# A change to a kernel

A Trainium2 kernel in Tile. Each change is traced through the code before it is run; then its result is given, and at the end why.

## The inputs

From the reference program:

~~~python
D_MODEL = 2048
BATCH = 1
SEQ = 256
DEPTH = 2
GRID_W = 64
CTX_LEN = 256
N_MIXERS = 3
EXPAND = 2
D_BRANCH = EXPAND * D_MODEL
FNET_GROUPS = 16
FNET_GROUP_DIM = D_BRANCH // FNET_GROUPS
ATTN_HEAD_DIM = 64
ATTN_Q_HEADS = D_BRANCH // ATTN_HEAD_DIM
ATTN_KV_HEADS = 8
ATTN_GROUP = ATTN_Q_HEADS // ATTN_KV_HEADS
WINDOW = 128
ATTN_BLOCK = 128
ROPE_BASE = 10000.0
GMLP_CHUNK = 128
GMLP_GROUPS = 16
GMLP_GROUP_DIM = D_BRANCH // GMLP_GROUPS
EPS = 1e-6
NEG_INF = -1e30
kernel_name = 'hybrid_fnet_swa_gmlp_prefix_dit'
_drawn_inputs = setup_inputs
def setup_inputs(seed: int = 0) -> dict:
    key = jax.random.key(seed)
    ks = jax.random.split(key, 18)
    n_of = [len(range(m, DEPTH, N_MIXERS)) for m in range(N_MIXERS)]
    kvw2 = 2 * ATTN_KV_HEADS * ATTN_HEAD_DIM
    def nrm(k, shape, s):
        return jax.random.normal(k, shape, jnp.float32) * s
    return {
        'x': nrm(ks[0], (BATCH, SEQ, D_MODEL), 1.0),
        'c': nrm(ks[1], (BATCH, D_MODEL), 1.0),
        'ctx': nrm(ks[2], (BATCH, CTX_LEN, D_MODEL), 1.0),
        'c_ctx': nrm(ks[3], (D_MODEL,), 1.0),
        'norm_g': 1.0 + nrm(ks[4], (DEPTH, D_MODEL), 0.02),
        'ada_w': nrm(ks[5], (DEPTH, D_MODEL, 3 * D_MODEL), 0.5 * D_MODEL ** -0.5),
        'ada_b': nrm(ks[6], (DEPTH, 3 * D_MODEL), 0.02),
        'w_out': nrm(ks[7], (DEPTH, D_BRANCH, D_MODEL), D_BRANCH ** -0.5),
        'fnet_w_in': nrm(ks[8], (n_of[0], D_MODEL, 2 * D_BRANCH), D_MODEL ** -0.5),
        'fnet_w_mix': nrm(ks[9], (n_of[0], FNET_GROUPS, FNET_GROUP_DIM, FNET_GROUP_DIM), FNET_GROUP_DIM ** -0.5),
        'attn_w_in': nrm(ks[10], (n_of[1], D_MODEL, 2 * D_BRANCH + kvw2), D_MODEL ** -0.5),
        'attn_sink': nrm(ks[11], (n_of[1], ATTN_Q_HEADS), 0.5),
        'gmlp_w_in': nrm(ks[12], (n_of[2], D_MODEL, 3 * D_BRANCH), D_MODEL ** -0.5),
        'gmlp_w_s': nrm(ks[13], (n_of[2], GMLP_GROUPS, GMLP_CHUNK, GMLP_CHUNK), GMLP_CHUNK ** -0.5),
        'gmlp_b_s': 1.0 + nrm(ks[14], (n_of[2], GMLP_GROUPS, GMLP_CHUNK), 0.02),
        'gmlp_ln_g': 1.0 + nrm(ks[15], (n_of[2], D_BRANCH), 0.02),
        'gmlp_ln_b': nrm(ks[16], (n_of[2], D_BRANCH), 0.02),
        'final_g': 1.0 + nrm(ks[17], (D_MODEL,), 0.02),
    }
def setup_inputs(seed=0):
    import zlib
    import numpy as np
    out = dict(_drawn_inputs(seed))
    spreads = {}
    factors = {'ctx': 4.084, 'norm_g': 8.0, 'ada_b': 4.499, 'attn_sink': 8.0, 'final_g': 2.823}
    for name, (base, spread) in spreads.items():
        noise = np.random.default_rng([zlib.crc32(name.encode()), seed]).standard_normal(out[name].shape)
        drawn = base * np.exp(spread * noise) if base else spread * noise
        out[name] = __import__('jax').numpy.asarray(drawn.astype(out[name].dtype))
    for name, factor in factors.items():
        out[name] = (out[name] * factor).astype(out[name].dtype)
    return out
~~~

## The kernel

This version passes the check below. Parts that the changes do not touch are left out, as marked.

~~~python
from contextlib import ExitStack, nullcontext
import numpy as np
import concourse.bass as bass
import concourse.tile as tile
from concourse import mybir
from concourse._compat import with_exitstack
from concourse.masks import make_identity
F32 = mybir.dt.float32
F32R = mybir.dt.float32r
AF = mybir.ActivationFunctionType
ALU = mybir.AluOpType
AX = mybir.AxisListType
P = 128
D = 2048
KT = D // P
DB = 4096
NB = DB // P
N = 256
# ... lines 19 to 23 left out
def tile_dit(ctx: ExitStack, tc: tile.TileContext, a: dict, out: bass.AP):
    nc = tc.nc
    V, S, PE, GP = nc.vector, nc.scalar, nc.tensor, nc.gpsimd
    const = ctx.enter_context(tc.tile_pool(name="const", bufs=1))
    rawp = ctx.enter_context(tc.tile_pool(name="raw", bufs=3))
    wsp = ctx.enter_context(tc.tile_pool(name="ws", bufs=6))
    actp = ctx.enter_context(tc.tile_pool(name="act", bufs=20))
    pp = ctx.enter_context(tc.tile_pool(name="ps", bufs=8, space=bass.MemoryType.PSUM))
    dram = ctx.enter_context(tc.tile_pool(name="dram", bufs=1, space=bass.MemoryType.DRAM))
    def psum():
        return pp.tile([P, 512], F32, tag="ps", name="ps")
    def raw(src, q=None):
        t = rawp.tile([P, D], F32, tag="raw", name="raw")
# ... lines 37 to 40 left out
    def act(dt=F32):
        return actp.tile([P, 512], dt, tag="act", name="act")
# ... lines 43 to 46 left out
    def split(h, l, src):
        S.copy(h, src)
        V.tensor_tensor(l, src, h.bitcast(F32), op=ALU.subtract)
# ... lines 50 to 59 left out
    def mm3(o, wh, wl, xh, xl, start, stop):
        PE.matmul(o, wh, xh, start=start, stop=False)
        PE.matmul(o, wh, xl, start=False, stop=False)
        return PE.matmul(o, wl, xh, start=False, stop=stop).ins
    epsd = const.tile([P, 1], F32, name="epsd")
    GP.memset(epsd, EPS)
    def root(r, v, t, src, bias=None, between=lambda: None):
# ... lines 67 to 71 left out
        V.tensor_tensor(t, r, r, op=ALU.mult)
        V.scalar_tensor_tensor(t, t, -0.5, v, op0=ALU.mult, op1=ALU.mult)
        return first, V.scalar_tensor_tensor(r, t, 1.5, r, op0=ALU.add, op1=ALU.mult).ins
# ... lines 75 to 140 left out
    sx = sta.enter_context(tc.tile_pool(name="sx", reuse_waits="tile", bufs=1))
    zd = [dram.tile([P, 512], F32, name=f"zd{b}") for b in range(NE)]
    wu0 = []
    with tc.tile_pool(name="st", reuse_waits="tile", bufs=1, side="right") as st, ExitStack() as sts:
# ... lines 145 to 156 left out
                t = rawp.tile([P, D], F32, tag="raw", name="raw")
# ... lines 158 to 177 left out
        for t in range(4):
            xn.append(sx.tile([P, D], F32, tag="xn", name="xn", bufs=4))
# ... lines 180 to 233 left out
        def turn_x(s, kps):
            o = {kp: psum() for kp in kps}
            for tt in range(2):
                for kp in kps:
                    for kk in range(2):
                        pe_end[0] = PE.transpose(o[kp][:, kk * N + tt * P : kk * N + (tt + 1) * P], xn[2 * s + tt][:, (2 * kp + kk) * P : (2 * kp + kk + 1) * P], ident).ins
            return o
        def copy_x(s, kp, o):
            xT[kp][s] = hxt() if kp < 4 else act()
            if kp % 2:
                S.copy(xT[kp][s], o)
# ... lines 245 to 250 left out
        def ada(*ns):
            with pinned():
                for n in ns:
# ... lines 254 to 258 left out
                    t = adat.pop(n)
                    for j in range(4):
                        pe_end[0] = PE.matmul(oa[which][j * 32 : (j + 1) * 32, :], c32[:, kg * 4 + j, :], t[:, j * 512 : (j + 1) * 512], start=kg == 0, stop=kg == 3).ins
                    if kg == 3:
                        rows.append((i, which, rows_of(which)))
        rows = []
        def rows_of(which):
            r = st.tile([P, 512], F32, tag="rows", name="rows")
            S.copy(r, oa.pop(which))
            return r
        def turn():
            i, which, r = rows.pop(0)
            o2 = psum()
            with pinned():
                for j in range(4):
                    pe_end[0] = PE.transpose(o2[:, j * P : (j + 1) * P], r[:, j * P : (j + 1) * P], ident).ins
            kq = slice(i * 4, i * 4 + 4)
            dst = gs0 if which else sh0
            mod = st.tile([P, 4, 2], F32, tag="mod", name="mod")
            V.tensor_reduce(mod, o2.rearrange("p (j r c) -> p j c r", j=4, r=4)[:, :, 0:2, :], axis=AX.X, op=ALU.add)
            V.tensor_tensor(dst[:, kq], mod, adab[:, 0, which, kq], op=ALU.add)
            if which:
                V.scalar_tensor_tensor(dst[:, kq], dst[:, kq], 1.0, ng[:, 0, kq], op0=ALU.add, op1=ALU.mult)
            else:
                V.tensor_scalar(sh16[:, kq], dst[:, kq], 16.0, None, op0=ALU.mult)
# ... lines 284 to 294 left out
        def z_split(i, t):
            h, l = ((wf if i % 2 else ws)(n, F32R) for n in ("wh", "wl"))
            split(h, l, t)
            return h, l
        def z_w(i, t, half):
            p = z_split(i, t[half])
            if half == 0:
                q = z_split(i, t[2])
                zb[i] = [tuple(x[:, b * 512 : (b + 1) * 512] for x in q) for b in range(NE - 4)]
            for j in (2 * half, 2 * half + 1):
# ... lines 305 to 311 left out
        def z_x(k):
            h, l = (ext(F32R), ext(F32R)) if k else (hxt(F32R), hxt(F32R))
            for s in range(2):
                q = slice(s * N, (s + 1) * N)
                t = xT[k // 2][s][:, (k % 2) * N : (k % 2 + 1) * N]
                V.scalar_tensor_tensor(t, t, gs0[:, k, s : s + 1], r_bc[:, q], op0=ALU.mult, op1=ALU.mult)
                S.activation(h[:, q], t, AF.Identity, bias=sh0[:, k, s : s + 1])
                z_l[k] = V.scalar_tensor_tensor(l[:, q], t, sh0[:, k, s : s + 1], h[:, q].bitcast(F32), op0=ALU.add, op1=ALU.subtract).ins
            zx[k] = (h, l)
        def z_step(k, bs=range(NE)):
            if not zo:
                zo.extend(psum() for _ in range(NE))
            with pinned():
                for b in bs:
                    pe_end[0] = mm3(zo[b], *zw[k][b], *zx[k], k == 0, k == KT - 1)
            if NE - 1 in bs:
                zx.pop(k)
        def hx_prep(k):
            i, kk = k // 2, k % 2
            h, l = h_tile(k), h_tile(k)
            for s in range(2):
                q = slice(s * N, (s + 1) * N)
                rw = rawx[i][s][:, kk * N : (kk + 1) * N]
                S.activation(h[:, q], rw, AF.Copy, scale=gs0[:, k, s : s + 1])
                V.scalar_tensor_tensor(l[:, q], rw, gs0[:, k, s : s + 1], h[:, q].bitcast(F32), op0=ALU.mult, op1=ALU.subtract)
            h, l = (x.rearrange("p (s j) -> p s j", s=2) for x in (h, l))
            with tc.issue_after(z_l[min(k + 1, k // 4 * 4 + 3)]):
                for s in range(2):
                    V.scalar_tensor_tensor(f0[:, k, s : s + 1], rawx[i][s][:, kk * N : kk * N + 1], gs0[:, k, s : s + 1], sh16[:, k, s : s + 1], op0=ALU.mult, op1=ALU.add)
                V.tensor_copy(h[:, :, 0], f0[:, k, :])
                V.tensor_tensor(l[:, :, 0], f0[:, k, :], h[:, :, 0].bitcast(F32), op=ALU.subtract)
            hx.append((h, l))
# ... lines 344 to 409 left out
        extp.append(sts.enter_context(tc.tile_pool(name="extp", reuse_waits="tile", bufs=10, side="right")))
        r3.append(sts.enter_context(tc.tile_pool(name="raw3", reuse_waits="tile", bufs=1, side="right")))
# ... lines 412 to 415 left out
        for i in range(4):
            for j in range(4):
# ... lines 418 to 436 left out
                if i == 2 and j == 2:
                    cst = wsp.tile([P, 4, P], F32, tag="ws", name="cst")
                    nc.gpsimd.dma_start(cst, a["cst"])
                    split(ch, cl, cst)
# ... lines 441 to 455 left out
    for i in range(2):
        t = act(F32R).rearrange("p (k c) -> p k c", c=64)
        split(t[:, :, 0:32], t[:, :, 32:64], wsr[:, i * 256 : (i + 1) * 256].rearrange("p (k c) -> p k c", c=32))
        sphl.append(t)
    ua = us.enter_context(tc.tile_pool(name="ua", reuse_waits="tile", bufs=2))
    def load_m(g):
# ... lines 462 to 466 left out
        V.tensor_tensor(mt[:, 0], m[:, 0], m[:, 1], op=ALU.add)
        V.tensor_tensor(mt[:, 1], m[:, 0], m[:, 1], op=ALU.subtract)
        split(mh, lr, mt)
        o = psum()
        mm3(o[:, 0:GD], ch[:, 0, :], cl[:, 0, :], mh[:, 0, :], lr[:, 0, :], True, False)
        PE.matmul(o[:, 0:GD], ch[:, 2, :], mh[:, 1, :], start=False, stop=False)
        PE.matmul(o[:, 0:GD], ch[:, 2, :], lr[:, 1, :], start=False, stop=True)
        mm3(o[:, GD : 2 * GD], ch[:, 1, :], cl[:, 1, :], mh[:, 1, :], lr[:, 1, :], True, True)
        o2 = psum()
        PE.matmul(o2[0:96, 0:GD], ch[:, 3, 0:96], mh[:, 0, :], start=True, stop=False)
        PE.matmul(o2[0:96, 0:GD], ch[:, 3, 0:96], lr[:, 0, :], start=False, stop=True)
        pqh = ua.tile([P, 512], F32R, tag="pqh", name="pqh")
        pql = ua.tile([P, 512], F32R, tag="pql", name="pql")
        split(pqh, pql, o)
        sp = ua.tile([96, GD], F32R, tag="sp", name="sp")
        S.activation(sp, o2[0:96, 0:GD], AF.Copy, scale=mk[:, g : g + 1])
        V.scalar_tensor_tensor(sp[64:96, :], o2[64:96, 0:GD], mk[64:96, g : g + 1], sp[64:96, :].bitcast(F32), op0=ALU.mult, op1=ALU.subtract)
        return pqh, pql, sp
    parts = (("m", 128, 256), ("p", 0, 130))
    fd = [dram.tile([P, 512], F32, name=f"fd{b}") for b in range(NB)]
    rawu = us.enter_context(tc.tile_pool(name="rawu", reuse_waits="tile", bufs=1))
    up = us.enter_context(tc.tile_pool(name="up", reuse_waits="tile", bufs=2))
    asp = up.tile([96, 2, 130], F32R, name="asp", bufs=1)
    for g in range(G):
        w = load_u(g) if g else wu0
        if g == 0:
            am = []
            for i in range(2):
                mh = up.tile([P, 2, P], F32R, name=f"mh{i}", bufs=1)
                ml = up.tile([P, 2, P], F32R, name=f"ml{i}", bufs=1)
                for z in (mh, ml):
                    for s in range(2):
                        S.activation(z[:, s], ident, AF.Copy, scale=0.0)
                am.append((mh, ml))
# ... lines 501 to 503 left out
        def part(xs, ks=range(KT)):
            for nm, c0, c1 in xs:
                if nm not in oa:
                    oa[nm] = psum()[0:127, 0 : 2 * (c1 - c0)].rearrange("p (s j) -> p s j", s=2)
            for k in ks:
                for nm, c0, c1 in xs:
                    wh, wl = w[k // 8][nm]
                    h, l = hx[k]
                    mm3(oa[nm], wh[:, k % 8, :], wl[:, k % 8, :], h[:, :, c0:c1], l[:, :, c0:c1], k == 0, k == KT - 1)
        if g < G - 1:
            part(parts[:1])
        else:
            mix()
            part(parts)
        if g == 0:
            o2 = psum()[0:64, 0:260].rearrange("p (s j) -> p s j", s=2)
            for k in range(KT):
                for x_ in hx[k]:
                    sp_end = PE.matmul(o2, sphl[k // 8][:, k % 8], x_[:, :, 0:130], start=k == 0 and x_ is hx[k][0], stop=k == KT - 1 and x_ is hx[k][1]).ins
            osl = up.tile([32, 2, 130], F32, name="osl", bufs=1)
            S.copy(osl, o2[32:64])
            osp = up.tile([32, 2, 130], F32, name="osp", bufs=1)
            V.tensor_tensor(osp, o2[0:32], osl, op=ALU.add)
            S.copy(asp[0:32], osp)
            S.copy(asp[64:96], osp)
            V.tensor_tensor(asp[32:64], osp, asp[0:32].bitcast(F32), op=ALU.subtract)
# ... lines 530 to 532 left out
        split(mh[0:127, :, 1:128], ml[0:127, :, 1:128], oa["m"][:, :, 1:128])
        if g < G - 1:
            if g:
                mix()
            part(parts[1:])
        ph = up.tile([127, 2, 130], F32R, tag="aph", name="aph")
        pl = up.tile([127, 2, 130], F32R, tag="apl", name="apl")
        split(ph, pl, oa["p"])
        def mix(g=g, mh=mh, ml=ml, ph=ph, pl=pl, pqh=pqh, pql=pql, sp=sp):
            for db in range(2):
# ... lines 543 to 546 left out
                mm3(gv, pqh[0:127, q2], pql[0:127, q2], mh[0:127], ml[0:127], True, True)
                gc = psum()
                gcv = gc[:, 0:260].rearrange("p (s j) -> p s j", s=2)
                PE.matmul(gcv, sp[:, q], asp, start=True, stop=False)
                mm3(gcv, pqh[0:127, q], pql[0:127, q], ph, pl, False, True)
                gsb = up.tile([P, 2, P], F32, tag="gsb", name="gsb")
                S.copy(gsb, gv)
                ft = up.tile([P, 2, N], F32, tag="ft", name="ft")
                V.tensor_tensor(ft[:, :, 0:128], gcv[:, :, 0:128], gsb, op=ALU.subtract)
                V.tensor_tensor(ft[:, :, 129:256], gcv[:, :, 1:128], gsb[:, :, 1:128], op=ALU.add)
                S.copy(ft[:, :, 128:129], gcv[:, :, 128:129])
# ... lines 558 to 561 left out
    def ada_done(i):
        layer, which, dst = ((0, 2, gt0), (1, 1, gs1), (1, 0, sh1), (1, 2, gt1))[i]
        ns = dst.shape[-1]
        V.tensor_tensor(dst, acc[:, i, 0, :, 0:ns], acc[:, i, 1, :, 0:ns], op=ALU.add)
        V.tensor_tensor(dst, dst, adab[:, layer, which, :, 0:ns], op=ALU.add)
        if (layer, which) == (1, 1):
            V.scalar_tensor_tensor(dst, dst, 1.0, ng[:, 1], op0=ALU.add, op1=ALU.mult)
    def ada_jobs():
        for pieces in ((0,), (1, 2, 3)):
            for kh in range(2):
# ... lines 572 to 576 left out
                for i in pieces:
                    for fg in range(8):
                        w = raw(a["adw"][i, kh, fg])
                        for f in range(2):
                            wf = w[:, f * 1024 : (f + 1) * 1024]
                            for s in range(2 if i < 3 else 1):
                                V.tensor_tensor_reduce(junk if s == 0 and i < 3 else wf, wf, cb[:, s], 1.0, 0.0, ALU.mult, ALU.add, acc[:, i, kh, fg * 2 + f, s : s + 1])
# ... lines 584 to 591 left out
    acc = adat.tile([P, 4, 2, KT, 2], F32, name="acc")
    with tc.tile_pool(name="yp", reuse_waits="tile", bufs=32) as ypool:
        ys = []
        for b in range(NB):
            y = ypool.tile([P, 512], F32, tag="y", name="y")
            ys.append(y)
        hs = []
        hs_end = [None] * 3
        def make_hs(k):
# ... lines 601 to 603 left out
            for s in range(2):
                q = slice(s * N, (s + 1) * N)
                t = xt[:, q]
                V.scalar_tensor_tensor(t, t, gs0[:, k, s : s + 1], r_bc[:, q], op0=ALU.mult, op1=ALU.mult)
                hs_end[1] = S.activation(h[:, q], t, AF.Identity, bias=sh0[:, k, s : s + 1]).ins
                hs_end[0] = V.scalar_tensor_tensor(l[:, q], t, sh0[:, k, s : s + 1], h[:, q].bitcast(F32), op0=ALU.add, op1=ALU.subtract).ins
            hs.append((h, l))
        with tc.tile_pool(name="zp", reuse_waits="tile", bufs=2) as zp:
            def z_out(b, o):
# ... lines 613 to 615 left out
                V.tensor_tensor(y, y, z, op=ALU.mult)
# ... lines 617 to 621 left out
            for kg in range(4):
                wr = rawp.tile([P, D], F32, tag="raw", name="raw")
                last_dma[0] = nc.sync.dma_start(wr.rearrange("p (b c) -> p b c", b=4), a["wz"][NE - 4 : NE, :, kg * 512 : (kg + 1) * 512].rearrange("b p c -> p b c")).ins
                w = []
                for i in range(2):
                    make_hs(kg * 4 + i * 2)
                    with tc.issue_after(hs_end[0]) if kg else nullcontext(), tc.issue_after(hs_end[1]) if kg else nullcontext():
                        w.append(half_split(wr, i))
                    make_hs(kg * 4 + i * 2 + 1)
                for j in range(4):
                    k = kg * 4 + j
                    for b in range(4):
                        wh, wl = w[b // 2]
                        q = slice((b % 2) * 512 + j * P, (b % 2) * 512 + (j + 1) * P)
                        mm3(o4[b], wh[:, q], wl[:, q], hs[k][0], hs[k][1], k == 0, k == KT - 1)
# ... lines 637 to 641 left out
            for b in range(NE):
# ... lines 643 to 645 left out
                V.tensor_tensor(ys[b], ys[b], z, op=ALU.mult)
            for b in range(NE + 4, NB):
# ... lines 648 to 651 left out
                for k in range(KT):
                    wh, wl = w[k // 8]
                    q = slice((k % 8) * P, (k % 8 + 1) * P)
                    mm3(o, wh[:, q], wl[:, q], hs[k][0], hs[k][1], k == 0, k == KT - 1)
# ... lines 656 to 658 left out
        def y_split0(i):
            for j in range(2):
                h, l = hxt(F32R), hxt(F32R)
                split(h, l, ys[i % 16 * 2 + j])
                yy[i, j] = (h, l)
        def evac0(k, o):
            t = xin.pop(0)
            for s in range(2):
                q = slice(s * N, (s + 1) * N)
                e = V.scalar_tensor_tensor(t[:, q], o[:, q], gt0[:, k, s : s + 1], t[:, q], op0=ALU.mult, op1=ALU.add).ins
            x1.append(t)
# ... lines 670 to 672 left out
            if k in (13, 14):
                late.append(t2)
            elif 0 < k < 15:
                V.tensor_tensor(sqs[0], sqs[0], t2, op=ALU.add)
            else:
                sqs.append(t2)
            if k == 15:
                with tc.issue_after(e):
                    for t2 in late:
                        add_end[0] = V.tensor_tensor(sqs[0], sqs[0], t2, op=ALU.add).ins
# ... lines 683 to 686 left out
        for i in range(32):
# ... lines 688 to 693 left out
            if kg >= 12:
                for k in range(sw * 8 + (kg - 12) * 2, sw * 8 + (kg - 12) * 2 + 2):
                    t = act()
                    nc.gpsimd.dma_start(t, a["xT"][:, k, :])
                    xin.append(t)
            for _ in range(ada_rate.get(i, 1)):
                next(ada)
            if i == 31:
                kv_raw = raw(a["wkv"][0])
                kv_h = wsp.tile([P, 1024], F32R, tag="ws", name="wh")
                kv_l = wsp.tile([P, 1024], F32R, tag="ws", name="wl")
                kv_w.append(S.copy(kv_h, kv_raw[:, 0:1024]).ins)
            if i == 24:
                S.activation(junk[:, 0:1], epsd, AF.Sqrt)
            edge = kg in (0, 15)
            for j, b in [(j, b) for b in range(8) for j in range(2)] if edge else [(j, b) for j in range(2) for b in range(8)]:
                q = slice(b * P, (b + 1) * P)
                mm3(o[b], w[j][0][:, q], w[j][1][:, q], *yy[i, j], kg + j == 0, kg * 2 + j == NB - 1)
                if kg == 15 and j == 1:
# ... lines 713 to 719 stand in the diff
            p_end[0] = PE.transpose(o[:, j * P : (j + 1) * P], x1[c * 4 + j][:, tb * P : (tb + 1) * P], ident).ins
        turned.append((tb, c, o))
    def x1_out(tb, c, o):
        t = act()
        S.copy(t, o)
        nc.scalar.dma_start(x1d[tb, :, c * 512 : (c + 1) * 512], t)
    p_end, turned = [None], []
    o = psum()
    p_end[0] = PE.transpose(o[0:KT, 0:P], gt1.rearrange("p k s -> p (k s)"), ident).ins
    gr = const.tile([KT, P], F32, name="gr")
    with tc.issue_after(sq_end[0]):
        S.copy(gr, o[0:KT, 0:P])
    nc.gpsimd.dma_start(gated.rearrange("o (k p) -> (o k) p", p=P), gr)
    for c in range(2):
        with tc.issue_after(p_end[0]):
            for tb in range(2):
                x1_turn(tb, c)
    with tc.issue_after(sq_end[0]):
        for _ in range(2):
            x1_out(*turned.pop(0))
    o = psum()
    for i in (1, 0):
        for t in range(4):
            with tc.issue_after(p_end[0]):
                p_end[0] = PE.matmul(o[:, t * 64 : (t + 1) * 64], sqs[i][:, t * P : (t + 1) * P], ones[:, 0:1].broadcast_to([P, 64]), start=i == 1 and t == 0, stop=i == 0 and t == 3).ins
    qr, qv, qt = (const.tile([P, 4], F32, name=f"q{n}") for n in "rvt")
    with tc.issue_after(add_end[0]):
        add_end[0] = V.tensor_tensor(kv_l, kv_raw[:, 0:1024], kv_h.bitcast(F32), op=ALU.subtract).ins
    with tc.issue_after(add_end[0]):
        rooted, q_end = root(qr, qv, qt, o.rearrange("p (t c) -> p t c", c=64)[:, 0:4, 0])
    with tc.issue_after(rooted):
        for _ in range(2):
            x1_out(*turned.pop(0))
    with tc.issue_after(p_end[0]):
        for tb in range(2):
# ... lines 755 to 757 left out
    for s in range(2):
        o = psum()[:, 0:N]
        for t in range(2):
            with tc.issue_after(p_end[0]):
                p_end[0] = PE.matmul(o[:, t * P : (t + 1) * P], qr[:, 2 * s + t : 2 * s + t + 1].broadcast_to([P, P]), ident, start=True, stop=True).ins
        spread = S.copy(r_bc1[:, s * N : (s + 1) * N], o).ins
        rows1.append(o)
    with tc.issue_after(p_end[0]):
        for tb in range(2):
# ... lines 767 to 773 left out
    V.tensor_scalar(nsink, sink, -1.0, None, op0=ALU.mult)
    def roped(dst, src, tb, pool, tag="rt", eng=V):
        t2 = pool.tile([P, 512], F32, tag=tag, name="rt")
        sv = src.rearrange("p (h d) -> p h d", d=64)
        eng.tensor_tensor(dst.rearrange("p (h d) -> p h d", d=64), sv, rope[:, 0, tb, :].unsqueeze(1).broadcast_to([P, 8, 64]), op=ALU.mult)
        s4 = src.rearrange("p (h a t i) -> p h a t i", a=2, t=2, i=16)
        t4 = t2.rearrange("p (h a t i) -> p h a t i", a=2, t=2, i=16)
        sn = rope[:, 1, tb, :].rearrange("p (a t i) -> p a t i", a=2, t=2)
        for t in range(2):
            eng.tensor_tensor(t4[:, :, :, t, :], s4[:, :, :, 1 - t, :], sn[:, :, t, :].unsqueeze(1).broadcast_to([P, 8, 2, 16]), op=ALU.mult)
        eng.tensor_tensor(dst, dst, t2, op=ALU.add)
    with tc.tile_pool(name="h1", reuse_waits="tile", bufs=16) as h1p:
        hx1 = []
        kT = []
        with tc.tile_pool(name="kvp", reuse_waits="tile", bufs=2) as kvp:
            hc1 = []
            for k in range(KT):
                hx = h1p.tile([P, 512], F32R, tag="h1", name="h1")
                hc = kvp.tile([P, 512], F32R, tag="h1c", name="h1c", bufs=16)
                t = kvp.tile([P, 512], F32, tag="ht", name="ht")
                for s, h in ((0, hx), (1, hc)):
                    q = slice(s * N, (s + 1) * N)
                    V.scalar_tensor_tensor(t[:, q], x1[k][:, q], gs1[:, k, s : s + 1], r_bc1[:, q] if k else rows1[s], op0=ALU.mult, op1=ALU.mult)
                    hx_act = S.activation(h[:, 0:N], t[:, q], AF.Identity, bias=sh1[:, k, s : s + 1]).ins
                    hx_end = V.scalar_tensor_tensor(h[:, N : 2 * N], t[:, q], sh1[:, k, s : s + 1], h[:, 0:N].bitcast(F32), op0=ALU.add, op1=ALU.subtract).ins
                if k == 0:
                    hx_first = (hx_end, hx_act)
                    with tc.issue_after(hx_act):
                        while turned:
                            x1_out(*turned.pop(0))
                hx1.append(hx)
                hc1.append(hc)
            o = [[psum() for _ in range(2)] for _ in range(4)]
            for kg in range(8):
                w = [(kv_h, kv_l)] if kg == 0 else ws_split(raw(a["wkv"][kg]))
                for j in range(2):
                    k = kg * 2 + j
                    if k == 1:
                        with tc.issue_after(hx_first[0]), tc.issue_after(hx_first[1]):
                            w.append(half_split(kv_raw, 1))
                    wh, wl = w[j]
                    for tb in range(4):
                        h = (hx1, hc1)[tb // 2][k]
                        c = (tb % 2) * P
                        for kv in range(2):
                            q = slice(kv * 512, (kv + 1) * 512)
# ... lines 820 to 832 stand in the diff
                else:
                    S.copy(t, o[tb][0])
                kr.append(t)
            for hp in range(4):
                o = psum()
                for tb in range(4):
                    PE.transpose(o[:, tb * P : (tb + 1) * P], kr[tb][:, hp * P : (hp + 1) * P], ident)
                t = act()
                S.copy(t, o)
                kT.append(t)
        y1 = []
        raw1, fin = [None], []
        oA, curw, kg1, yh = [], [None], [0], []
        with tc.tile_pool(name="at", reuse_waits="tile", bufs=2) as at:
            kk_hold = []
            kk, qq, obs, szs = {}, {}, {}, {}
# ... lines 849 to 855 left out
            def y_split(k):
# ... lines 857 to 860 left out
                split(t[:, 0:N], t[:, N : 2 * N], y1[k // 2][:, (k % 2) * N : (k % 2 + 1) * N])
                yh.append(t)
            def o1_step(k, os_, wh, wl):
                while len(yh) <= min(k + (6 if k < 12 else 2), NB - 1) and (len(yh) < 20 or fin):
                    y_split(len(yh))
                for tb in range(2):
                    mm3(os_[tb], yh[k][:, tb * P : (tb + 1) * P], yh[k][:, N + tb * P : N + (tb + 1) * P], wh, wl, k == 0, k == NB - 1)
            now, posts, rests, turns = [-1], [], [], {}
            def prep_kk(hk):
                kkh = at.tile([P, 512], F32R, tag="kkh", name="kkh")
                kkl = at.tile([P, 512], F32R, tag="kkl", name="kkl")
                b = (hk % 2) * 64
                src = kT[hk // 2][b : b + 64, :]
                with tc.issue_after(kk_hold[0]) if hk < 2 else nullcontext():
                    for c in (0, 64):
                        S.copy(kkh[c : c + 64, :], src)
                for c in (0, 64):
                    (GP if hk else V).tensor_tensor(kkl[c : c + 64, :], src, kkh[b : b + 64, :].bitcast(F32), op=ALU.subtract)
                kk[hk] = (kkh, kkl)
            def finish_q(hk, oq):
                qr = []
                for tb in range(2):
                    t = act()
                    if hk == 0:
                        roped(t, oq[tb], tb, actp, "act")
                    else:
                        t0 = act()
                        S.copy(t0, oq[tb])
                        roped(t, t0, tb, actp, "act", GP)
                    qr.append(t)
                if now[0] < 0:
                    prep_kk(hk)
                    for p2 in range(2):
                        defer.append(lambda p2=p2: q_cast(hk, p2, q_turn(p2, qr)))
                else:
                    posts.append((now[0] + 2, lambda: prep_kk(hk)))
                    for p2 in range(2):
                        turns[now[0] + 3 + p2] = lambda p2=p2: (hk, p2, q_turn(p2, qr))
            def q_turn(p2, qr):
                o = psum()
                for pr in range(2):
                    for tb in range(2):
                        c = (p2 * 2 + pr) * P
# ... lines 904 to 911 stand in the diff
                    V.tensor_tensor(qa[64:128, :], o[0:64, :], qa[0:64, :].bitcast(F32), op=ALU.subtract)
                    V.tensor_tensor(qb[0:64, :], o[64:128, :], qb[64:128, :].bitcast(F32), op=ALU.subtract)
                qq[hk, p2] = (qa, qb)
                second(low)
            def units():
                order = [("q", 0)]
                for hk in range(8):
                    if hk < 7:
                        order.append(("q", hk + 1))
                    order += [("z", b) for b in range(hk * 4, hk * 4 + 4)]
                for kind, n in order:
                    if kind == "q":
                        oq = []
                        for kg in range(4):
                            for i in range(2):
                                yield kind, n, kg * 2 + i, oq
# ... lines 928 to 935 left out
            pos = [0]
            def prep(u):
# ... lines 938 to 942 left out
                src = (kind, n, i // 2)
                if src not in raws1:
                    raws1[src] = raw(a["wq"][n, i // 2] if kind == "q" else a["wz1"][n])
                return half_split(raws1[src], i % 2)
            ready = {}
            def w_cast(n):
                if n >= len(ulist) or n in ready:
                    return
                kind, b, i, _ = ulist[n]
                if kind == "o":
                    if i:
                        ready[n] = ready[n - 1]
                        return
                    if b % 2 == 0:
                        raw1[0] = raw(a["wo1a"][b // 2])
                    t, i = raw1[0], b % 2
                    kg1[0] = b + 1
                else:
                    src = (kind, b, i // 2)
                    if src not in raws1:
                        raws1[src] = raw(a["wq"][b, i // 2] if kind == "q" else a["wz1"][b])
                    t, i = raws1[src], i % 2
                h = ws("wh", F32R)
                cast[0] = S.copy(h, t[:, i * 1024 : (i + 1) * 1024]).ins
                ready[n] = [h, None, t[:, i * 1024 : (i + 1) * 1024]]
            def w_low(n):
                if n < len(ulist) and ready[n][1] is None:
                    ready[n][1] = ws("wl", F32R)
                    V.tensor_tensor(ready[n][1], ready[n][2], ready[n][0].bitcast(F32), op=ALU.subtract)
# ... lines 972 to 977 stand in the diff
                kind, n, i, o = ulist[pos[0]]
                w = ready.pop(pos[0])[:2]
                if pos[0] == 3:
                    kk_hold.append(cast[0])
                pos[0] += 1
                if kind == "o":
                    if n == 0 and i == 0:
                        oA.extend([psum(), psum()])
                    o1_step(n * 2 + i, oA, *(t[:, i * 512 : (i + 1) * 512] for t in w))
                    return
                wh, wl = w
                if kind == "q":
                    if i == 0:
                        o += [psum(), psum()]
                    for j in range(2):
                        k = i * 2 + j
                        q = slice(j * 512, (j + 1) * 512)
                        for tb in range(2):
                            mm3(o[tb], hx1[k][:, tb * P : (tb + 1) * P], hx1[k][:, N + tb * P : N + (tb + 1) * P], wh[:, q], wl[:, q], k == 0, k == KT - 1)
                    if i == 7:
                        post(lambda: finish_q(n, o))
                else:
                    if i == 0:
# ... lines 1001 to 1035 stand in the diff
                p2, pr = (blk % 4) // 2, blk % 2
                kkh, kkl = kk[hk]
                q2 = qq[hk, p2][hh]
                mx = at.tile([P, 2], F32, tag="mx", name="mx")
                so = []
                for tb in range(2):
                    o = psum()
                    st = q2[:, (pr * 2 + tb) * P : (pr * 2 + tb + 1) * P]
                    PE.matmul(o, st, kkh, start=True, stop=False)
                    PE.matmul(o, st, kkl, start=False, stop=True)
                    V.tensor_tensor_reduce(o, o, mask[:, tb, :], -0.125, nsink[:, i : i + 1], ALU.add, ALU.min, mx[:, tb : tb + 1])
                    so.append(o)
                hds[i] = mx, so
            def s_exp(i):
                mx, so = hds[i]
                pt = at.tile([P, 2, 512], F32, tag="p", name="p")
                sm = at.tile([P, 2], F32, tag="sm", name="sm")
                es = at.tile([P, 2], F32, tag="es", name="es")
                for tb in range(2):
                    S.activation(pt[:, tb, :], so[tb], AF.Exp, bias=mx[:, tb : tb + 1], scale=-1.0, accum_out=sm[:, tb : tb + 1])
                S.activation(es, mx, AF.Exp, bias=sink[:, i : i + 1])
                hds[i] = pt, sm, es
            def s_norm(i):
                pt, sm, es = hds.pop(i)
                V.tensor_tensor(sm, sm, es, op=ALU.add)
                V.reciprocal(sm, sm)
# ... lines 1062 to 1108 stand in the diff
                emit_unit()
                if i >= 8 and defer:
                    defer.pop(0)()
            load_v(0)
# ... lines 1113 to 1127 stand in the diff
                    if i in turns:
# ... lines 1129 to 1139 stand in the diff
                    run(posts)
# ... lines 1141 to 1162 stand in the diff
                run(posts)
                now[0] += 1
                run(rests)
        with tc.tile_pool(name="fin", reuse_waits="tile", bufs=1) as fp:
            fin.append(fp)
            gbc = fp.tile([P, D], F32, name="gbc")
            nc.gpsimd.dma_start(gbc, gated.broadcast_to([P, D]))
            x2 = []
            for tb in range(2):
                x2.append([act() for _ in range(4)])
                for c in range(4):
                    nc.gpsimd.dma_start(x2[tb][c], x1d[tb, :, c * 512 : (c + 1) * 512])
            fg = fp.tile([P, D], F32, name="fg")
            nc.gpsimd.dma_start(fg, a["fg"].broadcast_to([P, D]))
            ss = fp.tile([P, 10], F32, name="ss")
            def evac(tb, cb, o):
                q, t, x = slice(cb * 512, (cb + 1) * 512), act(), x2[tb][cb]
                V.tensor_tensor(t, o, gbc[:, q], op=ALU.mult)
                V.tensor_tensor(x, x, t, op=ALU.add)
                S.activation(t, x, AF.Square, accum_out=ss[:, tb * 4 + cb : tb * 4 + cb + 1])
                if cb < 3:
                    GP.tensor_tensor(x, x, fg[:, q], op=ALU.mult)
            def part(tb, j, o):
                q, t, x = slice(1536 + j * 256, 1792 + j * 256), act()[:, 0:256], x2[tb][3][:, j * 256 : (j + 1) * 256]
                V.tensor_tensor(t, o, gbc[:, q], op=ALU.mult)
                V.tensor_tensor(x, x, t, op=ALU.add)
                S.activation(t, x, AF.Square, accum_out=ss[:, 8 + j : 9 + j])
            def known(tb, w, src, b):
                t = fp.tile([P, 1], F32, tag=f"kn{w}{tb}", name="kn")
                if w > 1:
                    V.tensor_reduce(t, src, axis=AX.X, op=ALU.add)
                    src = t
                u = fp.tile([P, 1], F32, tag=f"ku{w}{tb}", name="ku")
                V.tensor_scalar(u, src, 1.0 / D, b, op0=ALU.mult, op1=ALU.add)
# ... lines 1197 to 1204 left out
            for kg in range(16):
                w = ws_split(raw(a["wo1b"][kg]))
                for j in range(2):
                    k = kg * 2 + j
                    wh, wl = w[j]
                    for tb in range(2):
                        for c in range(2):
                            q = slice(c * 512, (c + 1) * 512)
                            mm3(o[tb][c], yh[k][:, tb * P : (tb + 1) * P], yh[k][:, N + tb * P : N + (tb + 1) * P], wh[:, q], wl[:, q], k == 0, k == NB - 1)
# ... lines 1214 to 1217 left out
            def step(k, tb, wh, wl, q=slice(0, 512)):
                mm3(o[tb][:, q], yh[k][:, tb * P : (tb + 1) * P], yh[k][:, N + tb * P : N + (tb + 1) * P], wh[:, q], wl[:, q], k == 0, k == (NB - 1, NB - 5)[tb])
            def finish(tb, col, base):
                r, v, t = (fp.tile([P, 1], F32, name=f"f{n}{tb}") for n in "rvt")
                root(r, v, t, ss[:, col : col + 1], base)
                for c in (2, 0, 3, 1):
                    t = x2[tb][c]
                    if c == 3:
                        V.scalar_tensor_tensor(t, t, r, fg[:, c * 512 : (c + 1) * 512], op0=ALU.mult, op1=ALU.mult)
                    elif c == 2:
                        V.tensor_scalar(t, t, r, None, op0=ALU.mult)
                    else:
                        S.activation(t, t, AF.Copy, scale=r)
                    (nc.scalar if tb and c == 1 else nc.sync).dma_start(out[tb * P : (tb + 1) * P, c * 512 : (c + 1) * 512], t)
            held = []
            for kg in range(8):
# ... lines 1234 to 1236 left out
                else:
                    w = []
                    for i in range(2):
                        if kg * 2 + i < 13:
                            for j in range(2):
                                h, l = act(F32R), act(F32R)
                                split(h, l, t[:, (i * 2 + j) * 512 : (i * 2 + j + 1) * 512])
                                w.append((h, l))
# ... lines 1245 to 1247 left out
                for j in range(4):
# ... lines 1249 to 1251 left out
                    else:
                        held.append((kg * 4 + j, w[j]))
# ... lines 1254 to 1260 left out
            V.tensor_tensor(t, o[1], gbc[:, 1536:2048], op=ALU.mult)
            V.tensor_tensor(x, x, t, op=ALU.add)
            for j in range(2):
                oh = psum()[:, 0:256]
                for i, (k, (wh, wl)) in enumerate(held[-4:]):
                    q = slice(j * 256, (j + 1) * 256)
                    mm3(oh, yh[k][:, P : 2 * P], yh[k][:, N + P : 2 * N], wh[:, q], wl[:, q], i == 0, i == 3)
                part(1, j, oh)
# ... lines 1269 to 1274 left out
def _tables():
# ... lines 1276 to 1293 left out
    pos = np.stack([np.floor(tok / 64), tok % 64], 1)
    an = (pos[:, :, None] * inv[None, None, :]).astype(f64)
# ... lines 1296 to 1305 left out
def _layout(i):
# ... lines 1307 to 1312 left out
    m["xT"] = ac(xp.T.reshape(KT, P, 512).transpose(1, 0, 2))
    feat = lambda v: v.reshape(v.shape[:-1] + (-1, P))
    m["cc"] = ac(np.stack([i["c"][0].reshape(KT, P), i["c_ctx"].reshape(KT, P)], -1).transpose(1, 0, 2))
    b = i["ada_b"].reshape(2, 3, KT, P).transpose(3, 0, 1, 2)
    m["adab"] = ac(np.stack([b, b], -1))
    g = i["norm_g"].reshape(2, KT, P).transpose(2, 0, 1)
# ... lines 1319 to 1325 left out
    sp = np.concatenate([wf[:, :DB].reshape(KT, P, G, GD)[..., 0], wf[:, :DB].reshape(KT, P, G, GD)[..., 128]], -1)
    m["wsp"] = ac(sp.transpose(1, 0, 2).reshape(P, KT * 32))
# ... lines 1328 to 1332 left out
    m["wz"] = ac(wf[:, DB + 512 :].reshape(KT, P, NB - 4, P).transpose(2, 1, 0, 3).reshape(NB - 4, P, D))
# ... lines 1334 to 1341 left out
    m["wz1"] = ac(wa[:, DB + 1024 :].reshape(KT, P, NB, P).transpose(2, 1, 0, 3).reshape(NB, P, D))
# ... lines 1343 to 1361 left out
~~~

## The check

Each version is built for the chip and then run in the instruction-level simulator with its race detector on. The run must end, and the outputs must be finite and agree with the reference within bounds. A version can fail by a data race, a semaphore race, a deadlock, NaN or inf, wrong values, a read of memory that it has not written, or a refusal by the build. The simulator fills memory that was never written with NaN and refuses most reads of bytes that still belong to an earlier tile. Tile gives a tile its slot at its first write; tiles of one tag take their slots in the order in which the code first writes them, while other ready work may be reordered; a deadlock over slots is found when the kernel is built.

## Change 1, to the kernel above

~~~diff
--- before.py
+++ after.py
@@ -713,7 +713,7 @@
                     evac0(sw * 8 + b, o[b])
     x1d = dram.tile([2, P, D], F32, name="x1d")
     gated = dram.tile([1, D], F32, name="gated")
-    vd = dram.tile([8, 32, 16, P], F32, name="vd")
+    vd = dram.tile([8, 32, 16, 64], F32, name="vd")
     def x1_turn(tb, c):
         o = psum()
         for j in range(4):
@@ -820,13 +820,10 @@
                             mm3(o[tb][kv], h[:, c : c + P], h[:, N + c : N + c + P], wh[:, q], wl[:, q], k == 0, k == KT - 1)
             kr = []
             for tb in range(4):
-                for half in range(2):
-                    t = kvp.tile([P, 4, 2, 64], F32R, tag="v", name="v", bufs=3)
-                    src = o[tb][1][:, half * 256 : (half + 1) * 256].rearrange("p (h d) -> p h d", d=64)
-                    split(t[:, :, 0, :], t[:, :, 1, :], src)
-                    for g in range(4):
-                        dst = vd[half * 4 : half * 4 + 4, :, tb * 4 + g, :].rearrange("h j c -> j h c")
-                        nc.gpsimd.dma_start(dst, t[g * 32 : g * 32 + 32].rearrange("p h s d -> p h (s d)").bitcast(F32))
+                t = kvp.tile([P, 512], F32, tag="v", name="v", bufs=4)
+                S.copy(t, o[tb][1])
+                for g in range(4):
+                    nc.gpsimd.dma_start(vd[:, :, tb * 4 + g, :].rearrange("h j d -> j h d"), t[g * 32 : g * 32 + 32].rearrange("p (h d) -> p h d", d=64))
                 t = kvp.tile([P, 512], F32, tag="kr", name="kr", bufs=4)
                 if tb < 2:
                     roped(t, o[tb][0], tb, kvp)
@@ -904,8 +901,8 @@
                         PE.transpose(o[:, (pr * 2 + tb) * P : (pr * 2 + tb + 1) * P], qr[tb][:, c : c + P], ident)
                 return o
             def q_cast(hk, p2, o):
-                qa = at.tile([P, 512], F32R, tag="qa", name="qa", bufs=3)
-                qb = at.tile([P, 512], F32R, tag="qb", name="qb", bufs=3)
+                qa = at.tile([P, 512], F32R, tag="qa", name="qa", bufs=4)
+                qb = at.tile([P, 512], F32R, tag="qb", name="qb", bufs=4)
                 S.copy(qa[0:64, :], o[0:64, :])
                 S.copy(qb[64:128, :], o[64:128, :])
                 def low():
@@ -972,6 +969,16 @@
             def w_prep(n):
                 w_cast(n)
                 w_low(n)
+            def second(f):
+                if now[0] < 0:
+                    f()
+                else:
+                    rests.append((now[0], f))
+            def post(f):
+                if now[0] < 0:
+                    f()
+                else:
+                    posts.append((now[0] + 1, f))
             def emit_unit():
                 if pos[0] >= len(ulist):
                     return
@@ -1001,35 +1008,24 @@
                         o.append(psum())
                     for k in range(i * 8, i * 8 + 8):
                         q = slice((k % 8) * P, (k % 8 + 1) * P)
-                        mm3(o[0][:, 0:N], wh[:, q], wl[:, q], hx1[k][:, 0:N], hx1[k][:, N : 2 * N], k == 0, k == KT - 1)
+                        for part in (0, 1) if k < KT - 1 else (1, 0):
+                            if part == 0:
+                                PE.matmul(o[0], wh[:, q], hx1[k], start=k == 0, stop=k == KT - 1)
+                            else:
+                                PE.matmul(o[0][:, 0:N], wl[:, q], hx1[k][:, 0:N], start=False, stop=False)
                     if i == 1:
-                        post(lambda: finish_z(n, o[0][:, 0:N]))
-            def post(f):
-                if now[0] < 0:
-                    f()
-                else:
-                    posts.append((now[0] + 1, f))
+                        post(lambda: finish_z(n, o[0]))
             def finish_z(n, o):
-                if n % 2 == 0:
-                    szs[n // 2] = at.tile([P, 2, N], F32, tag="th", name="th")
-                th = szs[n // 2][:, n % 2, :]
-                S.activation(th, o, AF.Tanh, scale=0.5)
-                def rest():
-                    V.scalar_tensor_tensor(th, th, 1.0, o, op0=ALU.add, op1=ALU.mult)
-                    zdone.add(n)
-                    emit_y(n // 2)
-                second(rest)
-            def second(f):
-                if now[0] < 0:
-                    f()
-                else:
-                    rests.append((now[0], f))
-            zdone = set()
-            def emit_y(quad):
-                if not {2 * quad, 2 * quad + 1} <= zdone or quad not in obs:
-                    return
-                y1.append(act())
-                V.scalar_tensor_tensor(y1[quad], obs.pop(quad).rearrange("p b n -> p (b n)"), 0.5, szs.pop(quad).rearrange("p b n -> p (b n)"), op0=ALU.mult, op1=ALU.mult)
+                if n % 4 == 0:
+                    szs[n // 4] = at.tile([P, 4, N], F32, tag="th", name="th", bufs=1)
+                th = szs[n // 4][:, n % 4, :]
+                zs = at.tile([P, N], F32, tag="zs", name="zs", bufs=2)
+                S.copy(zs, o[:, N : 2 * N])
+                def total():
+                    V.tensor_tensor(zs, o[:, 0:N], zs, op=ALU.add)
+                    S.activation(th, zs, AF.Tanh, scale=0.5)
+                    rests.append((now[0] + 1, lambda: V.scalar_tensor_tensor(th, th, 1.0, zs, op0=ALU.add, op1=ALU.mult)))
+                second(total)
             pts, hds = {}, {}
             def s_max(i):
                 hk, blk, hh = i // 8, i // 2, i % 2
@@ -1062,47 +1058,30 @@
                 for tb in range(2):
                     S.activation(pt[:, tb, :], pt[:, tb, :], AF.Copy, scale=sm[:, tb : tb + 1])
                 pts[i] = pt
-            ph, pl = (at.tile([P, 16, 4, 2, 32], F32R, tag=n, name=n, bufs=1) for n in ("ph", "pl"))
+            pall = at.tile([P, 2, 16, 4, 2, 32], F32, tag="pall", name="pall", bufs=1)
             vrep = [None]
             def load_v(hk):
-                vrep[0] = at.tile([P, 16, P], F32R, tag="vr", name="vr", bufs=1)
+                vrep[0] = at.tile([P, 16, 64], F32, tag="vr", name="vr", bufs=1)
                 for b in range(4):
-                    nc.gpsimd.dma_start(vrep[0][b * 32 : b * 32 + 32].bitcast(F32), vd[hk])
-            def head(i):
-                c = i % 2 * 2 + i // 2 % 2
-                return ph[:, :, c], pl[:, :, c]
+                    nc.gpsimd.dma_start(vrep[0][b * 32 : b * 32 + 32], vd[hk])
             def x_turn(i):
-                t = at.tile([P, 2, 512], F32, tag="pt", name="pt", bufs=1)
-                V.transpose(t.rearrange("p t n -> p (t n)"), pts.pop(i).rearrange("p t n -> p (t n)"))
-                pts[i] = t.rearrange("p t (b i) -> p b t i", i=32)
-            def x_high(i):
-                S.copy(head(i)[0], pts[i])
-            def x_low(i):
-                h, l = head(i)
-                V.tensor_tensor(l, pts.pop(i), h.bitcast(F32), op=ALU.subtract)
-            def stage_o(quad):
+                V.transpose(pall[:, i % 2, :, i // 2 % 4].rearrange("p b t i -> p t b i"), pts.pop(i).rearrange("p t (b j) -> p t b j", j=32))
+            def stage_o():
                 oo = [psum() for _ in range(4)]
                 for b in range(16):
-                    for x in (pl, ph):
+                    for hh in range(2):
                         for g in range(4):
                             q = slice(g * 32, g * 32 + 32)
-                            PE.matmul(oo[g][:, 0:N], vrep[0][q, b, :], x[q, b].rearrange("p c t i -> p (c t i)"), start=b == 0 and x is pl, stop=b == 15 and x is ph)
+                            PE.matmul(oo[g][hh * 64 : hh * 64 + 64, 0:N], vrep[0][q, b, :], pall[q, hh, b].rearrange("p k t i -> p (k t i)"), start=b == 0, stop=b == 15)
                 return oo
-            def evac_o(quad, oo):
-                ob = obs[quad] = at.tile([P, 2, N], F32, tag="ob", name="ob", bufs=1)
-                def part(g, hh, c):
-                    dst = ob[hh * 64 : hh * 64 + 64].rearrange("p b (t g i) -> p b t g i", t=2, g=4)[:, :, :, g, :]
-                    return dst, oo[g][c : c + 64, hh * P : hh * P + P].rearrange("p (b t i) -> p b t i", b=2, t=2)
-                for g in range(4):
-                    for hh in range(2):
-                        S.copy(*part(g, hh, 64))
-                def rest():
+            def emit_y(hk, oo):
+                th = szs.pop(hk)
+                for p2 in range(2):
+                    y1.append(act())
                     for g in range(4):
-                        for hh in range(2):
-                            dst, src = part(g, hh, 0)
-                            V.tensor_tensor(dst, src, dst, op=ALU.add)
-                    emit_y(quad)
-                second(rest)
+                        dst, z = (x.rearrange("p k (t g i) -> p k t g i", t=2, g=4)[:, :, :, g, :] for x in (y1[-1].rearrange("p (k n) -> p k n", k=2), th[:, p2 * 2 : p2 * 2 + 2]))
+                        src = oo[g][:, p2 * P : (p2 + 1) * P].rearrange("p (k t i) -> p k t i", k=2, t=2)
+                        V.scalar_tensor_tensor(dst, src, 0.5, z, op0=ALU.mult, op1=ALU.mult)
             for i in range(10):
                 w_prep(pos[0])
                 w_prep(pos[0] + 1)
@@ -1113,15 +1092,16 @@
             w_prep(pos[0])
             w_prep(pos[0] + 1)
             engines = {mybir.EngineType.PE, mybir.EngineType.DVE, mybir.EngineType.Activation}
-            share = (1, 2, 2, 3)
             def run(jobs):
                 for p in [p for p in jobs if p[0] <= now[0]]:
                     jobs.remove(p)
                     p[1]()
+            share = (1, 2, 2, 2, 2, 3, 2, 2)
             with tc.manual_schedule(engines=engines):
                 w_cast(pos[0] + 2)
                 for i in range(65):
-                    now[0], m, on = i, share[i % 4] if i < 64 else 4, i < 64
+                    on = i < 64
+                    now[0], m = i, share[i % 8] if on else 4
                     turned = None
                     if on:
                         s_max(i)
@@ -1129,11 +1109,9 @@
                         turned = turns.pop(i)()
                     if on:
                         s_exp(i)
-                    if i:
-                        x_low(i - 1)
+                    w_prep(pos[0] + 2)
                     if on:
                         s_norm(i)
-                    w_prep(pos[0] + 2)
                     run(rests)
                     for k in range(1, m):
                         w_cast(pos[0] + 2 + k)
@@ -1141,22 +1119,18 @@
                     if turned:
                         q_cast(*turned)
                     emit_unit()
-                    oo = stage_o(i // 4 - 1) if i % 4 == 0 and i else None
+                    oo = stage_o() if i % 8 == 0 and i else None
+                    if m > 1:
+                        w_low(pos[0] + 2)
                     if on:
                         x_turn(i)
-                    if m > 1:
-                        w_low(pos[0] + 2)
                     run(rests)
-                    if m == 1:
-                        w_cast(pos[0] + 2)
-                    if on:
-                        x_high(i)
                     for _ in range(m - 1):
                         w_low(pos[0] + 2)
                         emit_unit()
                     if oo:
-                        posts.insert(0, (i + 1, lambda q=i // 4 - 1, oo=oo: evac_o(q, oo)))
-                        if i % 8 == 0 and on:
+                        emit_y(i // 8 - 1, oo)
+                        if on:
                             load_v(i // 8)
                     w_cast(pos[0] + 2)
                 now[0] += 1
~~~

### Trace

1. Hunks in order.
 - `vd` last dim goes from 128 to 64.
 - The `kr` loop drops the half loop. Tag "v" becomes [P,512] F32 with bufs 4, one `S.copy`, and four DMAs per `tb`.
 - `q_cast`: tags "qa" and "qb" go from 3 to 4 slots.
 - `second` and `post` move above `emit_unit`.
 - The z unit uses a full PSUM bank; the high×low product sits in columns 256:512.
 - `finish_z`: "th" is [P,4,N] with bufs 1; "zs" is new with 2 slots. `zdone`, `obs` and "ob" go out of use.
 - `pall` replaces `ph`, `pl` and "pt"; `vr` is halved; `stage_o` uses F32 matmuls; `emit_y` replaces `evac_o`.
 - The loop has a new `share`, a moved `w_prep` and `w_low`, and no `x_high` or `x_low`.

2. V through DRAM. Key = tb·128+g·32+j. The write is `vd[:, :, tb * 4 + g, :].rearrange("h j d -> j h d")`, shape [32,8,64], from `t[g * 32 : g * 32 + 32]` seen as [32,8,64]; shapes agree. The 16 values of tb·4+g fill the third dim, so vd is written in full. `load_v` copies `vd[hk]` [32,16,64] to four 32-partition groups, so `vrep[g*32+j, b, d]` is v at key 32b+j. Tile tracks the `vd` dependency.

3. The transpose. `pts[i]` is [P,2,512], viewed as [P,2,16,32]. `pall[:, i % 2, :, i // 2 % 4]` is [P,16,2,32], turned to [P,2,16,32]. In strides of elements the output has t 32, b 256, i 1: three free dims. VectorE transposes 32×32 blocks, so row g·32+j gets the probability of token t·128+g·32+i at key 32b+j. Does a strided output suit this instruction? Each innermost run is one whole 32-element block row, and an operand may have dims of that number. The Trainium skill does not say more on transpose operands; a small risk stays.

4. `stage_o`: K=32, M=64, moving [32,256] with order k,t,i. The output is `oo[g][hh * 64 : hh * 64 + 64, 0:N]`. Could two row tiles meet in one bank? Each g has its own bank, and two live PSUM tiles never share one. For one g, hh 0 writes quadrants 0-1 and hh 1 quadrants 2-3. `start=b == 0` clears only the written quadrants, so the second start leaves the first half alone. Both operands are F32, as in the `ones` matmul, and start partitions are multiples of 32.

5. `emit_y`. `oo[g][:, p2 * P : (p2 + 1) * P]` is 128 = 2·2·32 columns. The destination [P,512] splits into k 2 and n 256 = t2·g4·i32; the `th` slice matches. y1 index is 2hk+p2, and the two chunks in it are blocks 4hk+2p2+k, with hh·64+d as partition: the old layout. The value is 0.5·o·(tanh+1)·z, as before. There is one PSUM input per VectorE instruction.

6. The z unit. For k=0, `PE.matmul(o[0], wh[:, q], hx1[k], start=k == 0` covers all 512 columns, then wl adds to 0:256. For k=15 the order is (1, 0), so the stop comes last. The moving size 512 is legal. `total` sums the two halves; the product terms are the three of `mm3`. `zs` is copied by ScalarE before VectorE reads it.

7. Loop counts. Ten units are emitted before the loop, so pos at i=8h is 10+16h. Cumulative emissions through j=0..7 are 1,3,5,7,9,12,14,16. Chunks z(4h..4h+3) occupy units 16+16h..23+16h and end in j=4, 5, 5, 6. Copies run at j=5, 6, 6, 7, and the final multiply at 6, 7, 7, 8. Is `zs` with two slots enough at j=6, where two copies come? The first `run(rests)` frees z0's slot before `run(posts)`; z1 takes the other. At j=7 z1 is freed before z3's copy. The last multiply, at j=8, precedes `emit_y` at the end of that iteration.

8. "th" with one slot. For h<7, the next group's first tanh is at 8(h+1)+5, after `emit_y(h)`. For hk=7 there is no q before it: z28 is units 120 and 121, done in i=55; its copy is posted for 56, and `total` runs in the second `run(rests)` of 56. That traces a tanh into szs[7] ahead of `emit_y(6, oo)` at the end of 56, which reads szs[6]. Is this a deadlock?

9. Following the wait. ScalarE's tanh needs the slot that VectorE's `emit_y(6)` frees. VectorE before it in 56 has the s_max work, the `w_low` of `w_prep(pos[0] + 2)`, s_norm, the z27 multiply, x_turn(56), the `total` add and the low part of `q_cast`. Their ScalarE inputs (exp, scaling, the weight cast, `S.copy(zs, ...)`, the copies of `q_cast`) all come before the tanh in ScalarE's order. `emit_y(6)` needs `stage_o`, whose inputs are pall through head 55, vrep and four banks. Scores of 56 are released by `s_exp(56)`, also before the tanh. The y1 slots: twelve y1 live, and the q tiles of hk 7 are freed by the turns at 55 and 56. m is 1 at i=56, so no cast lies between. So ScalarE stalls, VectorE goes on, and no cycle closes, provided the named engines keep an order each and not one order together. The printed code points to that: at m=2 `w_cast(pos[0] + 2 + k)` already asks for a seventh weight half-tile before the unit that holds the first is emitted, if `ws` draws on the six slots of `wsp`; that helper's lines are left out.

10. PSUM at i=8a: q accumulators 2, the p2=1 turn bank 1 (its low part runs in the second `run(rests)`), `oo` 4, and scores already freed: 7 of 8. At i=56: z28's bank 1, z29's 1, and 4: 6. `emit_y` frees the four in the same iteration. All fit.

11. Reuse of `pall` and `vr`. `stage_o` at 8a precedes x_turn(8a), which overwrites head 0; Tile orders VectorE behind the PE reads. `load_v(i // 8)` follows the PE reads likewise. All eight head places are written before each read.

12. Weights. Start: pos and pos+1 complete, pos+2 cast. m=1: `w_prep` completes pos+2, one emission, then a cast. m=3: casts +3 and +4; `w_low` for +3, then +4 in the loop. m=4 at i=64 calls `w_cast` up to +5, which returns at once past the end of `ulist`, and each low follows its cast. Each `ready.pop` finds both halves. Through i=64 the o units reach k=13 and split at most y1[8]; fourteen exist.

13. Space in `at`: qa and qb +4 KiB, vr −4, pt −4, ob −2, zs +2, th 0, pall equal to ph plus pl: −4 KiB. `kvp` grows by 2 KiB to about 56 KiB, below the later `at` on the same stack. Where yh is placed is left out.

14. Weighing: index maps, bank use, counts and slots close. The riskiest accesses are the single "th" slot at i=56, closed by VectorE's order up to `emit_y(i // 8 - 1, oo)`, and the strided transpose. The forecast is a pass, with a slot deadlock next and a refusal third.

Verdict before the run: it passes the check (chance of passing: 77 in 100).

### Result

The version passed the check.

## Why change 1 passed

A near version deadlocked:

~~~text
DeadlockException: Deadlock detected!
Tile raw_15300 (needed by I-15301, InstDMACopy from kernel.py::38) is waiting for a slot of tag 'raw' (without tag= or offset=, a tile's tag is its name) of pool 'raw' (bufs=3); all of that tag's slots are held by raw_14849, raw_15102, raw_15169.
Tile zs_14883 (needed by I-14884, InstTensorCopy from kernel.py::1023) is waiting for a slot of tag 'zs' (without tag= or offset=, a tile's tag is its name) of pool 'at' (bufs=1); all of that tag's slots are held by zs_14880.
[cut]
~~~

From that version to this one:

~~~diff
--- before.py
+++ after.py
@@ -1020,5 +1020,5 @@
                     szs[n // 4] = at.tile([P, 4, N], F32, tag="th", name="th", bufs=1)
                 th = szs[n // 4][:, n % 4, :]
-                zs = at.tile([P, N], F32, tag="zs", name="zs", bufs=1)
+                zs = at.tile([P, N], F32, tag="zs", name="zs", bufs=2)
                 S.copy(zs, o[:, N : 2 * N])
                 def total():
@@ -1097,5 +1097,5 @@
                     jobs.remove(p)
                     p[1]()
-            share = (1, 1, 2, 2, 2, 3, 2, 3)
+            share = (1, 2, 2, 2, 2, 3, 2, 2)
             with tc.manual_schedule(engines=engines):
                 w_cast(pos[0] + 2)
~~~

The tightest place is `zs` against `share`. A slot is taken by `S.copy(zs, ...)` and held until the deferred multiply, run from `rests` one iteration later. With `share = (1, 2, 2, 2, 2, 3, 2, 2)` the four chunks of each group but the last end at j=4, 5, 5, 6, so copies run at j=5, 6, 6, 7. At j=6 the first `run(rests)` frees the first slot, then `run(posts)` issues two copies. `bufs=2` holds both.

The near version's `(1, 1, 2, 2, 2, 3, 2, 3)` ends chunks at j=4, 5, 6, 7. Only i=55 ends two: 27 and 28. Both copies fall in i=56, on one slot. Chunk 27's multiply needs its tanh, queued on ScalarE behind the blocked copy. The message shows `zs_14883` waiting on `zs_14880`; the id gap fits the `th` tile made for n=28. So the pair is likely 27 and 28, and the `raw` wait likely follows from the stall.

The share line also keeps the fourth multiply at j=8 ahead of `emit_y`. In the near version it came at j=9, after `emit_y` had read `th`; that fault was not run separately.

The deciding rule is from the code and message: in-order ScalarE work cannot wait for a slot whose release needs its own later work, here the tanh before VectorE's multiply.

On a chip. No chip run of this version is shown, and a pass in the simulator leaves that open.

The trace in hindsight. The forecast was right. Step 7 decided it: the copies at 5, 6, 6, 7, two `zs` slots, and the last multiply at j=8 before `emit_y`, all of which recount correctly. Two slips did not change the outcome. Step 8's "For h<7" holds only for h<6, since for h=6 the next group's first tanh falls in i=56, as that step goes on to say. Step 10's "6" at i=56 leaves out the bank of hk 7's p2=1 turn, which is made at 56 and read by its low part in the second `run(rests)`; the count is 7 of 8, which still fits. Step 8's order at i=56 holds: chunk 28 is units 120 and 121, done in i=55, while chunk 27 ended in i=54. Step 13's −4 KiB and 56 KiB recount too. Step 9 rested on left-out lines for `ws` and on a guess about per-engine order under `manual_schedule`; the pass fits it. The result settles step 3's doubt about the strided transpose for the build and simulator only, and the single `th` slot for building.

To carry over. When an emission schedule changes beside a deferred release, list by iteration each tile's first write and last read, including the final group where the pattern shifts, and compare the overlap with `bufs`. Check too that the last deferred write precedes its reader.
